# A change to a kernel

A Trainium2 kernel in raw Bass. Each change is traced through the code before it is run; then its result is given, and at the end why.

## The inputs

From the reference program:

~~~python
D_MODEL = 1024
BATCH = 1
SEQ = 256
DEPTH = 2
EPS = 1e-6
BLOCK_Q = 128
D_FF = 2816
GLA_HEADS = 4
GLA_DK = 64
GLA_DV = 128
GLA_GATE_RANK = 16
GLA_GATE_NORMALIZER = 16.0
GLA_CHUNK = 64
FOX_HEADS = 8
FOX_DH = 64
DSA_HEADS = 16
DSA_DH = 64
DSA_LATENT = 256
IDX_HEADS = 8
IDX_DIM = 64
TOPK_MAX = 256
T5_BUCKETS = 32
T5_MAX_DIST = 128
N_EVEN = (DEPTH + 1) // 2
N_ODD = DEPTH // 2
EVEN_SIZES = (GLA_HEADS * GLA_DK, GLA_HEADS * GLA_DK, GLA_HEADS * GLA_DV, GLA_HEADS * GLA_DV, GLA_GATE_RANK,
              FOX_HEADS * FOX_DH, FOX_HEADS * FOX_DH, FOX_HEADS * FOX_DH, FOX_HEADS)
ODD_SIZES = (DSA_HEADS * DSA_DH, DSA_LATENT, IDX_HEADS * IDX_DIM, IDX_DIM, IDX_HEADS)
D_IN_EVEN = sum(EVEN_SIZES)
D_IN_ODD = sum(ODD_SIZES)
EVEN_SPLITS = tuple(int(v) for v in np.cumsum(EVEN_SIZES)[:-1])
ODD_SPLITS = tuple(int(v) for v in np.cumsum(ODD_SIZES)[:-1])
D_MIX_EVEN = GLA_HEADS * GLA_DV + FOX_HEADS * FOX_DH
D_MIX_ODD = DSA_HEADS * DSA_DH
N_HEADS = 8
def setup_inputs(seed=0):
    out = dict(first_inputs(seed))
    for name, value in second_inputs(seed + 1).items():
        if name != "x":
            out[name + "_2"] = value
    return out
def setup_inputs(seed=0):
    import zlib
    import numpy as np
    out = dict(_drawn_inputs(seed))
    spreads = {}
    factors = {'gla_b_gate': 5.069,
     'gla_norm_g': 3.243,
     'mla_kv_norm_g': 8.0,
     'final_norm_g': 2.691,
     'conv_dw_b_2': 7.91,
     'conv_ln_g_2': 26.032,
     'conv_ln_b_2': 24.769}
    for name, (base, spread) in spreads.items():
        noise = np.random.default_rng([zlib.crc32(name.encode()), seed]).standard_normal(out[name].shape)
        drawn = base * np.exp(spread * noise) if base else spread * noise
        out[name] = __import__('jax').numpy.asarray(drawn.astype(out[name].dtype))
    for name, factor in factors.items():
        out[name] = (out[name] * factor).astype(out[name].dtype)
    return out
~~~

## The kernel

This version passes the check below. Parts that the changes do not touch are left out, as marked.

~~~python
import math
from contextlib import ExitStack
import numpy as np
import concourse.bass as bass
from concourse import mybir
ALU = mybir.AluOpType
ACT = mybir.ActivationFunctionType
F32 = mybir.dt.float32
F32R = mybir.dt.float32r
I32 = mybir.dt.int32
P = 128
T = 256
TB = T // P
D = 1024
KT = D // P
# ... lines 16 to 31 left out
CT = CW // P
# ... lines 33 to 36 left out
BIAS_COLS = 384
# ... lines 38 to 43 left out
V_NORM, V_FINAL, V_GLA, V_MLA, V_MIXG, V_MIXB, V_FFNG, V_FFNB = 0, 48, 56, 57, 59, 75, 91, 107
# ... lines 45 to 67 left out
        self.sem, self.first, self.times, self.total = sem, {}, {}, 0
# ... lines 69 to 71 left out
    def at(self, stage, n=None):
        return self.first[stage] + (self.times[stage] if n is None else n)
def shifted(value, turn, per_turn):
    return value if turn is None else turn * per_turn + value
def build(nc, A, out, upto=None):
    ctx = ExitStack()
    def sb(name, shape, dt=F32):
        return ctx.enter_context(nc.sbuf_tensor(name, shape, dt))
    def signal(name):
        return Signal(ctx.enter_context(nc.semaphore(name)))
    STAGES = [("rms", "rms0"), ("ffn", "ffn0"), ("rms", "rms1"), ("even", "even"), ("rms", "rms2"), ("ffn", "ffn1"),
# ... lines 83 to 87 left out
    if upto is not None:
        STAGES = STAGES[:[s for _, s in STAGES].index(upto) + 1]
    KIND = {s: k for k, s in STAGES}
    CHUNKS_OF = {"ffn": 2 * FF_STEPS + 4 * len(DOWN["ffn"]), "sq": FF2_STEPS + 4 * len(DOWN["sq"]), "even": 16, "odd": 11, "mix": 26}
    base, n_chunks = {}, 0
    for kind, s in STAGES:
        base[s] = n_chunks
        n_chunks += CHUNKS_OF.get(kind, 0)
    raw = sb("raw", [P, RING, CHUNK])
    wh = sb("wh", [P, RING, CHUNK], F32R)
    wl = sb("wl", [P, RING, CHUNK], F32R)
    x = sb("x", [P, KT, T])
    xn = sb("xn", [P, KT, T])
# ... lines 101 to 106 stand in the diff
    vecT = sb("vecT", [P, 4, P])
    adaT = sb("adaT", [P, 2, 2, 48])
    fold = sb("fold", [P, 4, 2, KT])
    epsc = sb("epsc", [P, 2])
    early = sb("early", [P, 1])
    bias_rows = nc.dram_tensor("bias_rows", (16, BIAS_COLS), F32)
    nm = sb("nm", [P, 4, 2])
    rs = sb("rs", [P, 4, 2])
    ri = sb("ri", [P, 4, 2])
    cmask = sb("cmask", [P, 384])
    tri = sb("tri", [P, P])
    trib = sb("trib", [P, P], I32)
    wsm = sb("wsm", [P, KT, 136])
    bfox = sb("bfox", [P, 1])
# ... lines 121 to 126 left out
        def __init__(self, at=0):
# ... lines 128 to 147 left out
    glow = c.take(T)
    at_z = c.at
    zs, za, gk = c.take(2 * T), c.take(2 * T), c.take(2 * T)
    fz, fa, fsum = c.take(T), c.take(T), c.take(T)
# ... lines 152 to 169 left out
    kix, wix = c.take(T), c.take(T)
# ... lines 171 to 207 left out
    c = Carver(9 * 1024)
    bt = c.take(16 + 2 * BIAS_COLS)
    xin = c.take(TB * D, "p (b d) -> p b d", b=TB)
    rows = c.take(4 * P, "p (a d) -> p a d", a=4)
# ... lines 212 to 217 stand in the diff
    loaded = [signal(f"loaded{i}") for i in range(RING)]
    hi_made = signal("hi_made")
    lo_made = signal("lo_made")
    chunk_used = signal("chunk_used")
# ... lines 222 to 224 left out
    const_made = signal("const_made")
    setup_pe = signal("setup_pe")
    vec_made = signal("vec_made")
    x_ready = signal("x_ready")
# ... lines 229 to 234 stand in the diff
    xl_made = signal("xl_made")
    right_out = signal("right_out")
    a_made = signal("a_made")
    b_made = signal("b_made")
# ... lines 239 to 247 left out
    gla_act = signal("gla_act")
    gla_dve = signal("gla_dve")
# ... lines 250 to 253 left out
    mla_act = signal("mla_act")
# ... lines 255 to 285 left out
    cen_made = signal("cen_made")
    ln_made = signal("ln_made")
# ... lines 288 to 290 left out
    stored = signal("stored")
    x_ready.plan("in", 4)
    x_of, xstage, heads_of = {}, "in", {}
# ... lines 294 to 300 stand in the diff
                xh_made.plan(s, KT)
                xl_made.plan(s, KT)
            else:
                x_ready.plan(s, KT)
                xstage = s
        if kind == "even":
# ... lines 307 to 309 left out
            x_ready.plan(s, 4)
# ... lines 311 to 319 left out
        if kind == "mod":
            for g in (xn_made, xh_made, xl_made):
                g.plan(s, KT)
        if kind == "mix":
# ... lines 324 to 326 left out
            conv_made.plan(s, CONV_K * 2)
            for g, n in ((rope_pe, 4), (rope_dve, 4), (ao_made, 4), (cln_pe, 2), (cln_act, 3 + CT), (cln_dve, 1 + CT),
                         (xh_made, 1 + 2 + 4), (xl_made, 1 + 2 + 4), (merged, 4), (y_out, 4), (x_ready, 4)):
# ... lines 330 to 336 stand in the diff
            y_out.plan(s, KT)
        if s in heads_of:
            for g in (score_made, ns_made, p_made, pn_made, pt_made, pt_out, pv_made):
# ... lines 340 to 351 left out
    def xr(stage, k):
        src = x_of[stage]
# ... lines 354 to 358 left out
    def vec(tile, row):
        return vecT[:, tile, row:row + 1]
# ... lines 361 to 369 left out
    M_ACT = {n: i + 1 for i, n in enumerate(["small", *(f"wuk{i}" for i in four), "widx",
# ... lines 371 to 435 left out
    def _(sp):
# ... lines 437 to 445 left out
        for name, pattern, row, tile in t0:
            src = A[name].rearrange(pattern, d=P)
            sp.dma_start(rows[row:row + src.shape[0], tile, :], src).then_inc(in_loaded.sem, 16)
        for l in range(2):
            src = A["conv_dw_w_2"][l].rearrange("j (k d) -> (j k) d", d=P)
# ... lines 451 to 461 left out
        def load(c, src, view, turn=None, per_turn=0):
# ... lines 463 to 525 left out
        def sp_odd(s):
            for n, col in enumerate(ODD_COLS):
# ... lines 528 to 531 left out
                if n == 4:
# ... lines 533 to 536 left out
                    src = bass.AP(bias_rows, 0, [[1, P], [BIAS_COLS, 16], [1, T]])
# ... lines 538 to 571 left out
    def _(pool):
# ... lines 573 to 592 left out
        for at in (0, 256):
# ... lines 594 to 635 left out
        def pool_rope():
# ... lines 637 to 639 left out
            for i in range(2):
# ... lines 641 to 644 left out
                src = ang
                for part in TWO_PI:
                    link(pool.tensor_scalar(part_turns, turns, part, None, ALU.mult))
                    link(pool.tensor_tensor(red, src, part_turns, ALU.subtract))
                    src = red
# ... lines 650 to 675 left out
    def _(pe):
# ... lines 677 to 683 left out
        def pe_setup():
            pe.wait_ge(const_made.sem, N_IDENT)
            pe.wait_ge(x_loaded.sem, 16 * TB)
# ... lines 687 to 699 left out
        def pe_table():
            pe.wait_ge(const_made.sem, N_CONST)
            pe.wait_ge(table_loaded.sem, 16 * 2)
            pe.wait_ge(root_made.sem, 1)
            pe.matmul(bank[0][0:16, 0:BIAS_COLS], bt[0:32, 0:16], bt[0:32, 16:16 + BIAS_COLS], start=True,
                      stop=True).then_inc(setup_pe.sem, 1)
        def pe_rms(s):
            pe_stats(s, range(6 if KIND.get(x_of[s]) == "ffn" else 0, KT))
        def pe_stats(s, tiles):
# ... lines 709 to 720 stand in the diff
            per = n_in * STEP_BODY
            def pair(o, k, hi_w, lo_w, halves, start, stop):
                pe.matmul(o[:, 0:T], lo_w, halves[:, 0, :], start=start, stop=False, skip_group_check=True)
                return pe.matmul(o.rearrange("p (h t) -> p h t", h=2), hi_w, halves, start=False, stop=stop, skip_group_check=True)
# ... lines 725 to 773 left out
        def pe_chunk(s, n, c, tokens_out):
# ... lines 775 to 777 left out
            for m in range(2):
                for k in range(KT):
                    o = bank[2 + n % 2][:, m * T:(m + 1) * T]
                    if tokens_out:
                        tok = slice(m * P, (m + 1) * P)
                        col = slice(k * T, (k + 1) * T)
# ... lines 784 to 900 left out
        def pe_even(s, moving):
            c0 = base[s]
            def small():
# ... lines 904 to 910 stand in the diff
                for b in range(TB):
                    o = bank[7][:, b * T:(b + 1) * T]
                    pe.matmul(o, glow[0:16, b * P:(b + 1) * P], wgate[0:16, :], start=True, stop=False)
                    last = pe.matmul(o, ones[0:1, :], bgate[0:1, :], start=False, stop=True)
                last.then_inc(gla_pe.sem, 1)
            def cumulate():
                pe.wait_ge(gla_dve.sem, G_DVE["gk"])
                for m in range(2):
                    for b in range(TB):
# ... lines 920 to 922 left out
            def turn_keys():
                pe.wait_ge(gla_dve.sem, G_DVE["decayed"])
# ... lines 925 to 928 left out
            def scores():
                pe.wait_ge(gla_act.sem, G_ACT["keT"])
# ... lines 931 to 936 left out
            def chunk_states():
                pe.wait_ge(gla_dve.sem, G_DVE["A"])
# ... lines 939 to 960 left out
            def norm():
                pe.wait_ge(gla_act.sem, G_ACT["osq"])
# ... lines 963 to 974 left out
            pe.wait_ge(gla_dve.sem, G_DVE["o"])
            pe.wait_ge(gla_dve.sem, G_DVE["fsum"])
            pe_pairs(s)
            pe_out(s, c0 + 12)
        def pe_odd(s, moving):
            c0 = base[s]
            def turn_wuk():
                pe.wait_ge(mla_loaded.sem, 16)
                for g in range(4):
                    for j in range(4):
                        m = 4 * (g % 2) + j
                        last = pe.transpose(bank[QUAD[g]][:, j * P:(j + 1) * P], wuk[:, m, (g // 2) * P:(g // 2 + 1) * P], ident[:, :])
# ... lines 987 to 993 stand in the diff
                last.then_inc(mla_pe.sem, 1)
            def cnorm():
                pe.wait_ge(mla_act.sem, M_ACT["csq"])
                for l in range(2):
# ... lines 998 to 1005 stand in the diff
                pe.wait_ge(proj_out.sem, proj_out.at(s, 2))
                for h in range(8):
                    pe.wait_ge(mla_act.sem, M_ACT[f"relu{h - 4}"] if h >= 4 else M_ACT["widx"])
                    b = bank[QUAD[h % 4]]
                    for o, qt, kt in ((b[:, 0:P], slice(0, P), slice(0, P)), (b[:, P:384], slice(P, T), slice(0, T))):
                        last = pe.matmul(o, in_slots(O_QI, h)[:, qt], kix[half(h), kt], start=True, stop=True)
                    last.then_inc(mla_pe.sem, 1)
            def keys():
                pe.wait_ge(mla_act.sem, M_ACT["relu7"])
# ... lines 1015 to 1022 left out
            def values():
                pe.wait_ge(wuv_loaded.sem, 16 * 2)
                for g in range(4):
                    pe.wait_ge(mla_act.sem, M_ACT[f"K{g}"])
# ... lines 1027 to 1048 left out
        def pe_mix(s, moving):
# ... lines 1050 to 1078 left out
            for n in range(4):
# ... lines 1080 to 1087 left out
                for m in range(4):
                    for k in range(4):
                        at = slice(k * 512 + m * P, k * 512 + (m + 1) * P)
                        kk = 4 * (n // 2) + k
                        last = three(bank[first + m // 2][:, (m % 2) * T:(m % 2 + 1) * T], wh[:, c % RING, at], wl[:, c % RING, at],
                                     xh[:, kk, :], xl[:, kk, :], start=(k == 0), stop=(k == 3))
                last.then_inc(chunk_used.sem, 1)
            pe_out(s, c0 + 22)
        def pe_ln(s):
# ... lines 1097 to 1104 stand in the diff
                    pe.wait_ge(x_ready.sem, x_ready.at(xstage, k + 1))
                    for b in range(TB):
                        last = pe.transpose(bank[2 * q + b][:, (k % 4) * P:(k % 4 + 1) * P], x[:, k, b * P:(b + 1) * P], ident[:, :])
                last.then_inc(out_made.sem, 1)
        pe_setup()
        moving = None
        for (_, before), (kind, s) in zip([(None, None)] + STAGES, STAGES):
            if kind == "rms":
                pe_rms(s)
                if before == "ffn1":
# ... lines 1115 to 1130 left out
    def _(act):
        def hi(c, turn=None, per_turn=0):
# ... lines 1133 to 1138 left out
            act.activation(wh[:, c % RING, at], raw[:, c % RING, at], ACT.Copy).then_inc(hi_made.sem, 1)
        def act_setup():
            for q in range(4):
                act.wait_ge(setup_pe.sem, q + 1)
                act.activation(x[:, 2 * q:2 * q + 2, :].rearrange("p k t -> p (k t)"), bank[q][:, :], ACT.Copy).then_inc(x_ready.sem, 1)
        def act_table():
            rows8 = bt[0:16, 16 + BIAS_COLS:16 + 2 * BIAS_COLS]
            act.wait_ge(setup_pe.sem, 6)
            act.activation(rows8, bank[0][0:16, 0:BIAS_COLS], ACT.Copy, scale=8.0).then_inc(act_step.sem, 1)
            act.wait_ge(act_step.sem, 1)
            act.dma_start(bias_rows.ap(), rows8).then_inc(bias_stored.sem, 16)
        def act_squares(s, tiles):
            for k in tiles:
                act.wait_ge(x_ready.sem, xr(s, k))
# ... lines 1153 to 1158 stand in the diff
            act_squares(s, range(6 if KIND.get(x_of[s]) == "ffn" else 0, KT))
# ... lines 1160 to 1167 stand in the diff
            for k in range(KT):
                act.wait_ge(xn_made.sem, xn_made.at(s, k + 1))
                act.activation(xh[:, k, :], xn[:, k, :], ACT.Copy).then_inc(xh_made.sem, 1)
            if s == "rms0":
# ... lines 1172 to 1174 left out
        def act_ffn(s):
# ... lines 1176 to 1178 left out
            def step(i, st, turn):
                c = c0 + n_in * st
                mine = slice(2 * i, 2 * i + 2) if turn is None else bass.ds(i * 2, 2)
                if n_in == 1:
                    act.wait_ge(chunk_used.sem, shifted(c + 1, turn, per))
                    first = 2 + 2 * (st % 3)
                    act.activation(qa, psum[:, first:first + 2, T:2 * T], ACT.Copy).then_inc(right_out.sem, 1)
                    hi(c + RING, turn, per)
                    act.wait_ge(h_made.sem, shifted(h_made.at(s, st + 1), turn, STEP_BODY))
                    act.activation(hx[:, mine, 0, :], qh, ACT.Copy).then_inc(hh_made.sem, 1)
# ... lines 1189 to 1192 left out
                act.activation(ra, psum[:, 4:6, T:2 * T], ACT.Copy).then_inc(right_out.sem, 1)
# ... lines 1194 to 1197 left out
                act.activation(rb, psum[:, 6:8, T:2 * T], ACT.Copy).then_inc(right_out.sem, 1)
# ... lines 1199 to 1206 left out
            for g, j, c, _, _ in down_chunks(s):
                if KIND[s] == "sq" and j == len(DOWN["sq"]) - 1:
                    act.wait_ge(chunk_used.sem, c + 1)
                    for m in range(2):
# ... lines 1211 to 1213 left out
                        act.activation(qy[:, k % 4, :], bank[2 * (g % 2) + m][:, 0:T], ACT.Identity,
                                       scale=ada(int(s[2:]), 5, k, 1)).then_inc(y_out.sem, 1)
# ... lines 1216 to 1256 left out
        def act_pairs(s):
# ... lines 1258 to 1266 left out
            def evacuate(h):
                act.wait_ge(pt_made.sem, pt_made.at(s, h + 1))
                act.activation(pt[:, h % 4, :], bank[6 + h % 2][:, 0:384], ACT.Copy).then_inc(pt_out.sem, 1)
            def upper(p):
                act.wait_ge(pv_made.sem, pv_made.at(s, 2 * p + 2))
                act.activation(xh[:, X_TILE[s] + p, :], bank[p % 2][:, 0:T], ACT.Copy).then_inc(xh_made.sem, 1)
# ... lines 1273 to 1280 left out
                    upper(i - 2)
        def act_even(s):
            c0 = base[s]
            act.wait_ge(bias_stored.sem, 16)
# ... lines 1285 to 1291 stand in the diff
            def log_sigmoid():
                act.wait_ge(gla_dve.sem, G_DVE["fabs"])
                link(act.activation(za, za, ACT.Exp, scale=-1.0))
                link(act.activation(fa[32:40, :], fa[32:40, :], ACT.Exp, scale=-1.0))
                act.activation(za, za, ACT.Ln, bias=1.0).then_inc(gla_act.sem, 1)
                act.activation(fa[32:40, :], fa[32:40, :], ACT.Ln, bias=1.0).then_inc(gla_act.sem, 1)
            def cumulated():
                act.wait_ge(gla_pe.sem, G_PE["G"])
                act.activation(gs.rearrange("p m t -> p (m t)"), bank[7][:, :], ACT.Copy).then_inc(gla_act.sem, 1)
            def decays():
                act.wait_ge(gla_act.sem, G_ACT["gs"])
# ... lines 1303 to 1305 left out
                for m in range(2):
                    for ch in range(4):
                        end = (ch + 1) * CH
                        act.activation(eke[:, m, end - CH:end], gs[:, m, end - CH:end], ACT.Exp, scale=-1.0,
                                       bias=gs[:, m, end - 1:end])
                act.activation(egl, gs[:, :, CH - 1::CH], ACT.Exp).then_inc(gla_act.sem, 1)
            def keys():
                act.wait_ge(gla_pe.sem, G_PE["kt"])
                act.activation(keT.rearrange("p b m d -> p (b m d)"), bank[7][:, :], ACT.Copy).then_inc(gla_act.sem, 1)
            def squares():
                act.wait_ge(gla_pe.sem, G_PE["o"])
                act.activation(osq[:, 0:512], bank[6][:, :], ACT.Square)
                act.activation(osq[:, 512:1024], bank[7][:, :], ACT.Square).then_inc(gla_act.sem, 1)
            def norm():
                act.wait_ge(gla_pe.sem, G_PE["ostat"])
                act.activation(oroot[:, 0:512], bank[4][:, :], ACT.Sqrt, scale=1.0 / DV, bias=epsc[:, 0:1])
                act.activation(oroot[:, 512:1024], bank[5][:, :], ACT.Sqrt, scale=1.0 / DV, bias=epsc[:, 0:1]).then_inc(gla_act.sem, 1)
            def halves():
                act.wait_ge(chunk_used.sem, c0 + 12)
                act.wait_ge(gla_dve.sem, G_DVE["o"])
                act.activation(xh[:, 0:4, :].rearrange("p (a b) t -> p a b t", b=2), osq.rearrange("p (b a t) -> p a b t", a=2, b=2),
                               ACT.Copy).then_inc(xh_made.sem, 1)
# ... lines 1328 to 1336 left out
        def act_odd(s):
            c0 = base[s]
            act.wait_ge(ada_summed.sem, ada_summed.at("ffn2"))
            def turn_wuk():
                for g in range(4):
                    act.wait_ge(mla_pe.sem, M_PE[f"wuk{g}"])
# ... lines 1343 to 1350 stand in the diff
            def cnorm():
                act.wait_ge(mla_pe.sem, M_PE["cstat"])
                act.activation(root[:, :], bank[7][:, 0:T], ACT.Sqrt, scale=1.0 / LAT, bias=epsc[:, 0:1]).then_inc(mla_act.sem, 1)
            def index():
                act.wait_ge(mla_pe.sem, M_PE["widx"])
                act.activation(wixT.rearrange("p b h -> p (b h)"), bank[6][:, 0:16], ACT.Copy, scale=8 ** -0.5).then_inc(mla_act.sem, 1)
                for h in range(8):
# ... lines 1358 to 1360 left out
                    act.activation(rl[:, h % 2, :], bank[QUAD[h % 4]][:, 0:384], ACT.Relu, scale=SCALE).then_inc(mla_act.sem, 1)
            def keys():
                for g in range(4):
                    act.wait_ge(mla_pe.sem, M_PE[f"K{g}"])
                    act.activation(KTm[:, 2 * g:2 * g + 2, :].rearrange("p m t -> p (m t)"), bank[QUAD[g]][:, :], ACT.Copy).then_inc(mla_act.sem, 1)
            def values():
                for g in range(4):
                    act.wait_ge(mla_pe.sem, M_PE[f"V{g}"])
                    act.activation(Vm[:, g // 2, (g % 2) * 512:(g % 2 + 1) * 512], bank[QUAD[g]][:, :], ACT.Copy).then_inc(mla_act.sem, 1)
# ... lines 1370 to 1378 left out
        def act_rope():
            for dst, at in ((sinT, 1), (cosT, 3)):
                act.wait_ge(rope_made.sem, at)
                act.activation(dst, red, ACT.Sin).then_inc(rope_made.sem, 1)
        def act_mod(s, before):
            i = MODS.index(s)
            act.wait_ge(fold_made.sem, i // 2 + 1)
            for k in range(KT):
                act.wait_ge(xn_made.sem, xn_made.at(s, k + 1))
                act.activation(xh[:, k, :], xn[:, k, :], ACT.Identity, bias=fold[:, i, 1, k:k + 1]).then_inc(xh_made.sem, 1)
            hi(base[s] + 2)
        def act_ln_bias(s):
            if s == "final":
                return
            l, b = int(s[2]), V_MIXB if s[3] == "a" else V_FFNB
            for k in range(KT):
                act.wait_ge(ln_made.sem, ln_made.at(s, k + 1))
                act.activation(x[:, k, :], x[:, k, :], ACT.Identity, bias=vec(0, b + KT * l + k)).then_inc(x_ready.sem, 1)
        def act_mix(s):
# ... lines 1398 to 1407 left out
            act.activation(xh[:, 0:4, :], ao, ACT.Copy).then_inc(xh_made.sem, 1)
            act.wait_ge(cln_pe.sem, cln_pe.at(s, 1))
            act.activation(cmu, bank[6][:, 0:T], ACT.Copy, scale=1.0 / CW).then_inc(cln_act.sem, 1)
# ... lines 1411 to 1414 left out
            act.activation(root[:, :], bank[7][:, 0:T], ACT.Sqrt, scale=1.0 / CW, bias=epsc[:, 1:2]).then_inc(cln_act.sem, 1)
            for ct in range(CT):
                act.wait_ge(cln_dve.sem, cln_dve.at(s, 2 + ct))
                act.activation(ctmp[:, ct, :], cacc[:, ct, :], ACT.Silu, bias=vec(1, V_CLNB + 4 * l + ct)).then_inc(cln_act.sem, 1)
            for q in range(2):
                act.wait_ge(cln_act.sem, cln_act.at(s, 5 + 2 * q))
                act.activation(xh[:, 4 + 2 * q:6 + 2 * q, :], ctmp[:, 2 * q:2 * q + 2, :], ACT.Copy).then_inc(xh_made.sem, 1)
            hi(c0 + 19 + RING)
            for i in range(4):
# ... lines 1424 to 1426 left out
                act.activation(xh[:, 2 * i:2 * i + 2, :], xn[:, 2 * i:2 * i + 2, :], ACT.Copy).then_inc(xh_made.sem, 1)
# ... lines 1428 to 1430 left out
        def act_scaled(s, c0, l, part):
            for j in range(4):
                act.wait_ge(chunk_used.sem, c0 + j + 1)
                if j >= 2:
                    act.wait_ge(x_ready.sem, x_ready.at(s, j - 1))
                for m in range(2):
                    last = act.activation(yt[:, j % 2, m * T:(m + 1) * T], bank[2 + j % 2][:, m * T:(m + 1) * T], ACT.Identity,
                                          scale=ada(l, part, 2 * j + m, 1))
                last.then_inc(y_out.sem, 1)
# ... lines 1440 to 1452 stand in the diff
            for q in range(2):
                act.wait_ge(out_made.sem, q + 1)
                act.activation(xin[:, 0, q * 512:(q + 1) * 512], bank[2 * q][:, :], ACT.Copy).then_inc(out_copied.sem, 1)
        act_setup()
        for kind, s in STAGES:
            if kind == "rms":
# ... lines 1459 to 1475 left out
    def _(dve):
        def lo(c, turn=None, per_turn=0):
# ... lines 1478 to 1480 left out
            at = wide(c) if turn is None else slice(0, CHUNK)
            dve.tensor_tensor(wl[:, c % RING, at], raw[:, c % RING, at], wh[:, c % RING, at].bitcast(F32), ALU.subtract).then_inc(lo_made.sem, 1)
# ... lines 1483 to 1487 left out
            dve.wait_ge(vec_made.sem, 1)
        def xrest(s, k):
            dve.wait_ge(xh_made.sem, xh_made.at(s, k + 1))
# ... lines 1491 to 1510 stand in the diff
            c0 = base[s]
            per = n_in * STEP_BODY
            def step(i, st, turn):
                c = c0 + n_in * st
                mine = slice(2 * i, 2 * i + 2) if turn is None else bass.ds(i * 2, 2)
                if n_in == 1:
                    first = 2 + 2 * (st % 3)
                    dve.wait_ge(right_out.sem, shifted(right_out.at(s, st + 1), turn, STEP_BODY))
                    dve.tensor_tensor(qa, psum[:, first:first + 2, 0:T], qa, ALU.add).then_inc(a_made.sem, 1)
                    dve.wait_ge(a_made.sem, shifted(a_made.at(s, st + 1), turn, STEP_BODY))
                    dve.scalar_tensor_tensor(out=flat(qh), in0=flat(qa), scalar=0.0, in1=flat(qa), op0=ALU.max,
                                             op1=ALU.mult).then_inc(h_made.sem, 1)
                    lo(c + RING, turn, per)
                    dve.wait_ge(hh_made.sem, shifted(hh_made.at(s, st + 1), turn, STEP_BODY))
                    dve.tensor_tensor(hx[:, mine, 1, :], qh, hx[:, mine, 0, :].bitcast(F32), ALU.subtract).then_inc(hl_made.sem, 1)
# ... lines 1526 to 1529 left out
                dve.tensor_tensor(ra, psum[:, 4:6, 0:T], ra, ALU.add).then_inc(a_made.sem, 1)
                lo(c + RING, turn, per)
                dve.wait_ge(right_out.sem, shifted(right_out.at(s, 2 * st + 2), turn, 2 * STEP_BODY))
                dve.tensor_tensor(rb, psum[:, 6:8, 0:T], rb, ALU.add).then_inc(b_made.sem, 1)
                dve.wait_ge(act_made.sem, shifted(act_made.at(s, st + 1), turn, STEP_BODY))
                dve.wait_ge(b_made.sem, shifted(b_made.at(s, st + 1), turn, STEP_BODY))
                dve.tensor_tensor(fh, fs, rb, ALU.mult).then_inc(h_made.sem, 1)
                lo(c + 1 + RING, turn, per)
                dve.wait_ge(hh_made.sem, shifted(hh_made.at(s, st + 1), turn, STEP_BODY))
                dve.tensor_tensor(hx[:, mine, 1, :], fh, hx[:, mine, 0, :].bitcast(F32), ALU.subtract).then_inc(hl_made.sem, 1)
# ... lines 1540 to 1543 left out
            for g, j, c, _, _ in down_chunks(s):
                if j == len(DOWN[KIND[s]]) - 1:
# ... lines 1546 to 1555 left out
                    for m in range(2):
                        k = 2 * g + m
                        scale = 0.5 if KIND[s] == "ffn" else ada(int(s[2:]), 5, k, 1)
# ... lines 1559 to 1601 left out
        def dve_pairs(s):
# ... lines 1603 to 1620 left out
            def rest(p):
# ... lines 1622 to 1624 left out
                dve.tensor_tensor(xl[:, t, :], bank[p % 2][:, 0:T], xh[:, t, :].bitcast(F32), ALU.subtract).then_inc(xl_made.sem, 1)
# ... lines 1626 to 1634 left out
        def dve_out(s, c0):
            for j in range(4):
                dve.wait_ge(chunk_used.sem, c0 + j + 1)
                xs = x[:, 2 * j:2 * j + 2, :].rearrange("p k t -> p (k t)")
                dve.tensor_tensor(xs, bank[2 + j % 2][:, :], xs, ALU.add).then_inc(x_ready.sem, 1)
                if j < 3:
                    lo(c0 + j + RING)
        def dve_even(s):
            c0 = base[s]
# ... lines 1644 to 1650 stand in the diff
                dve.scalar_tensor_tensor(out=za, in0=zs, scalar=-1.0, in1=zs, op0=ALU.mult, op1=ALU.max).then_inc(gla_dve.sem, 1)
                dve.scalar_tensor_tensor(out=fa[32:40, :], in0=fz[32:40, :], scalar=-1.0, in1=fz[32:40, :], op0=ALU.mult,
                                         op1=ALU.max).then_inc(gla_dve.sem, 1)
            def log_sigmoid():
                dve.wait_ge(gla_act.sem, G_ACT["lnf"])
                dve.scalar_tensor_tensor(out=gk, in0=zs, scalar=0.0, in1=za, op0=ALU.min, op1=ALU.subtract).then_inc(gla_dve.sem, 1)
                link(dve.scalar_tensor_tensor(out=fz[32:40, :], in0=fz[32:40, :], scalar=0.0, in1=fa[32:40, :], op0=ALU.min,
                                              op1=ALU.subtract))
                dve.tensor_tensor_scan(fsum[32:40, :], onesT[32:40, :], fz[32:40, :], 0.0, ALU.mult, ALU.add).then_inc(gla_dve.sem, 1)
            def decayed():
                dve.wait_ge(gla_act.sem, G_ACT["decays"])
# ... lines 1662 to 1665 left out
                dve.tensor_tensor(flat(ke), pj[:, E_K, :], flat(eke), ALU.mult).then_inc(gla_dve.sem, 1)
                dve.wait_ge(gla_dve.sem, G_DVE["decayed"])
                link(dve.memset(AT[:, :, :], 0.0))
            def scores():
# ... lines 1670 to 1674 left out
                last.then_inc(gla_dve.sem, 1)
# ... lines 1676 to 1710 left out
        def dve_odd(s):
# ... lines 1712 to 1744 left out
            def mask():
# ... lines 1746 to 1748 left out
                dve.tensor_tensor(dm, dm, cmask[:, :], ALU.add).then_inc(mla_dve.sem, 1)
# ... lines 1750 to 1757 left out
        def dve_ada(s):
# ... lines 1759 to 1762 left out
            dve.tensor_scalar(adaT[:, l, 1, at], adaT[:, l, 0, at], 1.0, None, ALU.add).then_inc(ada_made.sem, 1)
        def dve_fold(l):
# ... lines 1765 to 1767 left out
            for n, (g, b) in enumerate(norms):
                i = 2 * l + n
                dve.tensor_tensor(fold[:, i, 0, :], vecT[:, 0, g:g + KT], part(3 * n + 1, 1), ALU.mult)
                if b is None:
                    last = dve.tensor_copy(fold[:, i, 1, :], part(3 * n, 0))
                else:
                    link(dve.tensor_tensor(fold[:, i, 1, :], vecT[:, 0, b:b + KT], part(3 * n + 1, 1), ALU.mult))
                    last = dve.tensor_tensor(fold[:, i, 1, :], fold[:, i, 1, :], part(3 * n, 0), ALU.add)
            last.then_inc(fold_made.sem, 1)
# ... lines 1777 to 1795 stand in the diff
                return
            l, g = int(s[2]), V_MIXG if s[3] == "a" else V_FFNG
            for k in range(KT):
                scaled(x, g + KT * l, k).then_inc(ln_made.sem, 1)
        def dve_mix(s):
            l, c0 = int(s[3:]), base[s]
            if s == "mix0":
                dve.wait_ge(ada_summed.sem, ada_summed.at("ffn3"))
            taps = [(j, ct) for j in range(CONV_K) for ct in range(2)]
            def convolve(count):
                for j, ct in taps[:count]:
                    n = j * 2 + ct
                    w, src = vec(2 + l, j * CT + ct), hpad[:, ct, j:j + T]
                    acc = bank[1][:, ct * T:(ct + 1) * T]
                    if j == 0:
                        dve.wait_ge(glu_made.sem, glu_made.at(s))
                        dve.tensor_scalar(acc, src, w, vec(1, V_DWB + 4 * l + ct), ALU.mult, ALU.add).then_inc(conv_made.sem, 1)
                    else:
                        dve.wait_ge(conv_made.sem, conv_made.at(s, n - 1))
                        dve.scalar_tensor_tensor(out=cacc[:, ct, :] if j == CONV_K - 1 else acc, in0=src, scalar=w, in1=acc,
                                                 op0=ALU.mult, op1=ALU.add).then_inc(conv_made.sem, 1)
                del taps[:count]
            def gated():
# ... lines 1819 to 1821 left out
                dve.tensor_tensor(hpad[:, :, CONV_K - 1:], tiles(0), tiles(2), ALU.mult).then_inc(glu_made.sem, 1)
            def rope(first):
                for i in range(2):
# ... lines 1825 to 1831 left out
                    dve.tensor_tensor(split(pm[:, n, :]), split(pm[:, n, :]), t, ALU.add).then_inc(rope_dve.sem, 1)
# ... lines 1833 to 1861 left out
            def merge(n):
                dve.wait_ge(chunk_used.sem, c0 + 20 + n + 1)
                for q in range(2):
# ... lines 1865 to 1867 left out
                    dve.tensor_tensor(m, m, t, ALU.add).then_inc(merged.sem, 1)
                for i in (2 * n, 2 * n + 1):
                    dve.wait_ge(xh_made.sem, xh_made.at(s, 3 + i + 1))
                    at = slice(2 * i, 2 * i + 2)
                    dve.tensor_tensor(xl[:, at, :], xn[:, at, :], xh[:, at, :].bitcast(F32), ALU.subtract).then_inc(xl_made.sem, 1)
# ... lines 1873 to 1875 left out
            for ct in range(CT):
                dve.scalar_tensor_tensor(out=cacc[:, ct, :], in0=cacc[:, ct, :], scalar=vec(1, V_CLNG + 4 * l + ct), in1=rstd[:, :],
                                         op0=ALU.mult, op1=ALU.mult).then_inc(cln_dve.sem, 1)
            for q in range(2):
                dve.wait_ge(xh_made.sem, xh_made.at(s, 2 + q))
                dve.tensor_tensor(xl[:, 4 + 2 * q:6 + 2 * q, :], ctmp[:, 2 * q:2 * q + 2, :],
                                  xh[:, 4 + 2 * q:6 + 2 * q, :].bitcast(F32), ALU.subtract).then_inc(xl_made.sem, 1)
# ... lines 1883 to 1889 left out
            dve.wait_ge(x_ready.sem, x_ready.at(x_of[s]))
            for j in range(4):
                dve.wait_ge(y_out.sem, y_out.at(s, j + 1))
                xs = flat(x[:, 2 * j:2 * j + 2, :])
                dve.scalar_tensor_tensor(out=xs, in0=xs, scalar=ALPHA, in1=yt[:, j % 2, :], op0=ALU.mult, op1=ALU.add).then_inc(x_ready.sem, 1)
# ... lines 1895 to 1906 stand in the diff
        dve_setup()
        lo(0)
        for (_, before), (kind, s) in zip([(None, None)] + STAGES, STAGES):
            if kind == "rms":
                dve_rms(s)
                if before == "ffn1":
                    dve_ada(before)
# ... lines 1914 to 1947 left out
~~~

## The check

Each version is built for the chip and then run in the instruction-level simulator with its race detector on. The run must end, and the outputs must be finite and agree with the reference within bounds. A version can fail by a data race, a semaphore race, a deadlock, NaN or inf, wrong values, a read of memory that it has not written, or a refusal by the build. The simulator fills memory that was never written with NaN and refuses most reads of bytes that still belong to an earlier tile.

## Change 1, to the kernel above

~~~diff
--- before.py
+++ after.py
@@ -101,6 +101,7 @@
     xx = sb("xx", [P, KT, 2, T], F32R)
     xh, xl = xx[:, :, 0, :], xx[:, :, 1, :]
     root = sb("root", [P, T])
+    col = sb("col", [P, 2, TB])
     rstd = sb("rstd", [P, T])
     ident = sb("ident", [P, P])
     ones = sb("ones", [P, P])
@@ -212,6 +213,7 @@
     psum = ctx.enter_context(nc.psum_tensor("bank", [P, 8, 512], F32))
     bank = [psum[:, i, :] for i in range(8)]
     STAT = 6
+    RSTD = bank[STAT][:, T:2 * T]
     ADA_BANK = {"ffn0": 0, "ffn1": 7, "ffn2": 7, "ffn3": 0}
     SCORES = (4, 5, 2, 3)
     QUAD = (0, 1, 4, 5)
@@ -229,6 +231,8 @@
     sq_made = signal("sq_made")
     stat_made = signal("stat_made")
     root_made = signal("root_made")
+    inv_made = signal("inv_made")
+    spread = signal("spread")
     rstd_made = signal("rstd_made")
     xn_made = signal("xn_made")
     xh_made = signal("xh_made")
@@ -294,7 +298,7 @@
     for kind, s in STAGES:
         x_of[s] = xstage
         if kind == "rms":
-            for g, n in ((sq_made, KT), (stat_made, 1), (root_made, 1), (rstd_made, 1)):
+            for g, n in ((sq_made, KT), (stat_made, 1), (root_made, 1), (inv_made, 1), (spread, 1), (rstd_made, int(s == "final"))):
                 g.plan(s, n)
             if s != "final":
                 xn_made.plan(s, KT)
@@ -330,7 +334,7 @@
                 g.plan(s, n)
             xstage = s
         if kind == "ln":
-            for g, n in ((stat_made, 2), (root_made, 2), (cen_made, 4), (sq_made, 4), (rstd_made, 1), (ln_made, KT), (x_ready, KT)):
+            for g, n in ((stat_made, 2), (root_made, 1), (inv_made, 1), (spread, 1), (cen_made, 4), (sq_made, 4), (rstd_made, 1), (ln_made, KT), (x_ready, KT)):
                 g.plan(s, n)
             xstage = s
         if kind == "sq":
@@ -709,12 +713,24 @@
             for k in tiles:
                 if KIND[s] == "rms":
                     pe.wait_ge(sq_made.sem, sq_made.at(s, k + 1))
+                    last = token_sums(k, k == 0, k == KT - 1)
                 else:
                     pe.wait_ge(x_ready.sem, xr(s, k))
-                src = xn if KIND[s] == "rms" else x
-                last = pe.matmul(bank[STAT][:, 0:T], ones[:, :], src[:, k, :], start=(k == 0), stop=(k == KT - 1))
+                    last = pe.matmul(bank[7][:, 0:T], ones[:, :], x[:, k, :], start=(k == 0), stop=(k == KT - 1))
             if tiles[-1] == KT - 1:
                 last.then_inc(stat_made.sem, 1)
+                if KIND[s] == "rms":
+                    pe_spread(s)
+        def token_sums(k, start, stop):
+            for b in range(TB):
+                last = pe.matmul(bank[STAT][:, b:b + 1], xn[:, k, b * P:(b + 1) * P], ones[:, 0:1], start=(start and b == 0), stop=stop,
+                                 skip_group_check=True)
+            return last
+        def pe_spread(s):
+            pe.wait_ge(inv_made.sem, inv_made.at(s))
+            for b in range(TB):
+                last = pe.matmul(RSTD[:, b * P:(b + 1) * P], col[:, 1, b:b + 1].broadcast_to((P, P)), ident[:, :], start=True, stop=True)
+            last.then_inc(spread.sem, 1)
         def pe_ffn(s, moving):
             n_in, steps = ffn_chunks(s)
             c0 = base[s]
@@ -904,7 +920,7 @@
                 pe.wait_ge(wsm_loaded.sem, 16 * 5)
                 for k in range(KT):
                     pe.wait_ge(xn_made.sem, xn_made.at(moving, k + 1))
-                    last = pe.matmul(bank[STAT][0:40, 0:T], wsm[:, k, 0:40], xn[:, k, :], start=(k == 0), stop=(k == KT - 1))
+                    last = pe.matmul(bank[0][0:40, 0:T], wsm[:, k, 0:40], xn[:, k, :], start=(k == 0), stop=(k == KT - 1))
                 last.then_inc(small_made.sem, 1)
             def z():
                 pe.wait_ge(gla_act.sem, G_ACT["glow"])
@@ -987,7 +1003,7 @@
                     last.then_inc(mla_pe.sem, 1)
             def small():
                 pe.wait_ge(wsm_loaded.sem, 16 * 8)
-                for o, cols in ((bank[6][:, 0:T], slice(0, P)), (bank[6][0:8, T:2 * T], slice(P, P + 8))):
+                for o, cols in ((bank[7][:, 0:T], slice(0, P)), (bank[7][0:8, T:2 * T], slice(P, P + 8))):
                     for k in range(KT):
                         pe.wait_ge(xn_made.sem, xn_made.at(moving, k + 1))
                         last = pe.matmul(o, wsm[:, k, cols], xn[:, k, :], start=(k == 0), stop=(k == KT - 1))
@@ -998,8 +1014,8 @@
                     last = pe.matmul(bank[7][:, 0:T], ones[:, :], csq[:, l * T:(l + 1) * T], start=(l == 0), stop=(l == 1))
                 last.then_inc(mla_pe.sem, 1)
             def index():
+                pe.wait_ge(mla_act.sem, M_ACT["small"])
                 pe_ada("ffn2")
-                pe.wait_ge(mla_act.sem, M_ACT["small"])
                 for b in range(TB):
                     last = pe.transpose(bank[6][:, b * 8:(b + 1) * 8], wix[0:8, b * P:(b + 1) * P], ident[0:8, 0:8])
                 last.then_inc(mla_pe.sem, 1)
@@ -1097,8 +1113,9 @@
             pe_stats(s, range(6 if s[3] == "b" else 0, KT))
             for k in range(KT):
                 pe.wait_ge(sq_made.sem, sq_made.at(s, k // 2 + 1))
-                last = pe.matmul(bank[7][:, 0:T], ones[:, :], xn[:, k, :], start=(k == 0), stop=(k == KT - 1))
+                last = token_sums(k, k == 0, k == KT - 1)
             last.then_inc(stat_made.sem, 1)
+            pe_spread(s)
         def pe_store():
             for q in range(2):
                 for k in range(4 * q, 4 * q + 4):
@@ -1153,6 +1170,9 @@
                 act.activation(xn[:, k, :], x[:, k, :], ACT.Square).then_inc(sq_made.sem, 1)
         def fetch(func):
             act.activation(early[:, :], epsc[:, 0:1], func)
+        def act_rstd(s):
+            act.wait_ge(spread.sem, spread.at(s))
+            act.activation(rstd[:, :], RSTD, ACT.Copy).then_inc(rstd_made.sem, 1)
         def act_rms(s):
             if s != "rms0":
                 fetch(ACT.Sqrt)
@@ -1160,8 +1180,9 @@
             if s == "rms0":
                 hi(0)
             act.wait_ge(stat_made.sem, stat_made.at(s))
-            act.activation(root[:, :], bank[STAT][:, 0:T], ACT.Sqrt, scale=1.0 / D, bias=epsc[:, 0:1]).then_inc(root_made.sem, 1)
+            act.activation(col[:, 0, :], bank[STAT][:, 0:TB], ACT.Sqrt, scale=1.0 / D, bias=epsc[:, 0:1]).then_inc(root_made.sem, 1)
             if s == "final":
+                act_rstd(s)
                 return
             if KIND[NEXT[s]] == "ffn":
                 fetch(ACT.Silu)
@@ -1285,7 +1306,7 @@
             act.wait_ge(ada_summed.sem, ada_summed.at("ffn0"))
             def small():
                 act.wait_ge(small_made.sem, 1)
-                act.activation(glow[0:16, :], bank[STAT][0:16, 0:T], ACT.Copy).then_inc(gla_act.sem, 1)
+                act.activation(glow[0:16, :], bank[0][0:16, 0:T], ACT.Copy).then_inc(gla_act.sem, 1)
             def z():
                 act.wait_ge(gla_pe.sem, G_PE["z"])
                 act.activation(zs, bank[7][:, :], ACT.Copy).then_inc(gla_act.sem, 1)
@@ -1343,8 +1364,8 @@
                     act.activation(wukT[:, g // 2, (g % 2) * 512:(g % 2 + 1) * 512], bank[QUAD[g]][:, :], ACT.Copy).then_inc(mla_act.sem, 1)
             def small():
                 act.wait_ge(mla_pe.sem, M_PE["small"])
-                act.activation(kix, bank[6][:, 0:T], ACT.Copy)
-                act.activation(wix[0:8, :], bank[6][0:8, T:2 * T], ACT.Copy).then_inc(mla_act.sem, 1)
+                act.activation(kix, bank[7][:, 0:T], ACT.Copy)
+                act.activation(wix[0:8, :], bank[7][0:8, T:2 * T], ACT.Copy).then_inc(mla_act.sem, 1)
             def csquares():
                 act.wait_ge(proj_out.sem, proj_out.at(s, O_C + 1))
                 act.activation(csq, pj[:, O_C, :], ACT.Square).then_inc(mla_act.sem, 1)
@@ -1440,13 +1461,12 @@
                 if j < 3:
                     hi(c0 + j + RING)
         def act_ln(s):
-            act.wait_ge(stat_made.sem, stat_made.at(s, 1))
-            act.activation(rstd[:, :], bank[6][:, 0:T], ACT.Copy, scale=1.0 / D).then_inc(root_made.sem, 1)
             for q in range(4):
                 act.wait_ge(cen_made.sem, cen_made.at(s, q + 1))
                 act.activation(xn[:, 2 * q:2 * q + 2, :], x[:, 2 * q:2 * q + 2, :], ACT.Square).then_inc(sq_made.sem, 1)
             act.wait_ge(stat_made.sem, stat_made.at(s, 2))
-            act.activation(root[:, :], bank[7][:, 0:T], ACT.Sqrt, scale=1.0 / D, bias=epsc[:, 1:2]).then_inc(root_made.sem, 1)
+            act.activation(col[:, 0, :], bank[STAT][:, 0:TB], ACT.Sqrt, scale=1.0 / D, bias=epsc[:, 1:2]).then_inc(root_made.sem, 1)
+            act_rstd(s)
             if s == STAGES[-1][1]:
                 act_ln_bias(s)
         def act_store():
@@ -1491,20 +1511,20 @@
             dve.tensor_tensor(xl[:, k, :], xn[:, k, :], xh[:, k, :].bitcast(F32), ALU.subtract).then_inc(xl_made.sem, 1)
         def dve_rms(s):
             dve.wait_ge(root_made.sem, root_made.at(s))
-            dve.reciprocal(rstd[:, :], root[:, :]).then_inc(rstd_made.sem, 1)
+            dve.reciprocal(col[:, 1, :], col[:, 0, :]).then_inc(inv_made.sem, 1)
             if s == "final":
                 return
-            dve.wait_ge(rstd_made.sem, rstd_made.at(s))
+            dve.wait_ge(spread.sem, spread.at(s))
             for k in range(KT):
-                scaled(xn, V_NORM + int(s[3:]) * KT, k).then_inc(xn_made.sem, 1)
+                scaled(xn, V_NORM + int(s[3:]) * KT, k, RSTD).then_inc(xn_made.sem, 1)
                 if k >= 1:
                     xrest(s, k - 1)
             xrest(s, KT - 1)
             if s == "rms0":
                 lo(1)
             lo(base[s] + 2)
-        def scaled(dst, gain, k):
-            return dve.scalar_tensor_tensor(out=dst[:, k, :], in0=x[:, k, :], scalar=vec(0, gain + k), in1=rstd[:, :],
+        def scaled(dst, gain, k, rstd=rstd[:, :]):
+            return dve.scalar_tensor_tensor(out=dst[:, k, :], in0=x[:, k, :], scalar=vec(0, gain + k), in1=rstd,
                                             op0=ALU.mult, op1=ALU.mult)
         def dve_ffn(s):
             n_in, steps = ffn_chunks(s)
@@ -1644,7 +1664,7 @@
             dve.wait_ge(ada_summed.sem, ada_summed.at("ffn0"))
             def small():
                 dve.wait_ge(small_made.sem, 1)
-                dve.tensor_scalar(fz[32:40, :], bank[STAT][32:40, 0:T], bfox[32:40, 0:1], None, ALU.add).then_inc(gla_dve.sem, 1)
+                dve.tensor_scalar(fz[32:40, :], bank[0][32:40, 0:T], bfox[32:40, 0:1], None, ALU.add).then_inc(gla_dve.sem, 1)
             def z():
                 dve.wait_ge(gla_dve.sem, G_DVE["fz"])
                 dve.wait_ge(gla_act.sem, G_ACT["z"])
@@ -1777,19 +1797,20 @@
         def dve_mod(s, before):
             i = MODS.index(s)
             dve.wait_ge(fold_made.sem, i // 2 + 1)
-            dve.wait_ge(rstd_made.sem, rstd_made.at(before))
+            dve.wait_ge(spread.sem, spread.at(before))
             def rest(k):
                 dve.wait_ge(xh_made.sem, xh_made.at(s, k + 1))
                 dve.scalar_tensor_tensor(out=xl[:, k, :], in0=xn[:, k, :], scalar=fold[:, i, 1, k:k + 1], in1=xh[:, k, :].bitcast(F32),
                                          op0=ALU.add, op1=ALU.subtract).then_inc(xl_made.sem, 1)
             for k in range(KT):
-                dve.scalar_tensor_tensor(out=xn[:, k, :], in0=x[:, k, :], scalar=fold[:, i, 0, k:k + 1], in1=rstd[:, :],
+                dve.scalar_tensor_tensor(out=xn[:, k, :], in0=x[:, k, :], scalar=fold[:, i, 0, k:k + 1], in1=RSTD,
                                          op0=ALU.mult, op1=ALU.mult).then_inc(xn_made.sem, 1)
                 if k >= 1:
                     rest(k - 1)
             rest(KT - 1)
             lo(base[s] + 2)
         def dve_ln_gain(s):
+            dve.wait_ge(rstd_made.sem, rstd_made.at(s))
             if s == "final":
                 for k in range(KT):
                     scaled(x, V_FINAL, k).then_inc(x_ready.sem, 1)
@@ -1895,12 +1916,13 @@
                 if j < 3:
                     lo(c0 + 22 + j + RING)
         def dve_ln(s):
-            dve.wait_ge(root_made.sem, root_made.at(s, 1))
+            dve.wait_ge(stat_made.sem, stat_made.at(s, 1))
             for q in range(4):
                 xs = x[:, 2 * q:2 * q + 2, :]
-                last = dve.tensor_tensor(xs, xs, rstd[:, :].unsqueeze(1).broadcast_to((P, 2, T)), ALU.subtract).then_inc(cen_made.sem, 1)
-            dve.wait_ge(root_made.sem, root_made.at(s, 2))
-            dve.reciprocal(rstd[:, :], root[:, :]).then_inc(rstd_made.sem, 1)
+                dve.scalar_tensor_tensor(out=xs, in0=bank[7][:, 0:T].unsqueeze(1).broadcast_to((P, 2, T)), scalar=-1.0 / D, in1=xs,
+                                         op0=ALU.mult, op1=ALU.add).then_inc(cen_made.sem, 1)
+            dve.wait_ge(root_made.sem, root_made.at(s))
+            dve.reciprocal(col[:, 1, :], col[:, 0, :]).then_inc(inv_made.sem, 1)
             if s == STAGES[-1][1]:
                 dve.wait_ge(rstd_made.sem, rstd_made.at(s))
                 dve_ln_gain(s)
~~~

### Trace

1. Hunks in order.
 - `col` [128,2,2] is added.
 - `RSTD` names bank 6, columns 256:512.
 - Signals `inv_made` and `spread` are added. Plans change: rms keeps `rstd_made` only for `final`; ln has `root_made` 1, `inv_made` 1, `spread` 1, `rstd_made` 1.
 - `pe_stats`: rms squares go through `token_sums` into bank 6 columns 0:2, and ln sums go to bank 7. `pe_spread` is added.
 - Even `small` moves from bank 6 to bank 0, with its ACT and DVE readers. Odd `small` moves from bank 6 to bank 7, with its ACT readers.
 - In odd `index`, the wait on `small` moves ahead of `pe_ada("ffn2")`.
 - `pe_ln`: squares go through `token_sums`, then the spread.
 - `act_rstd` is added. The ACT Sqrt now works on [128,2], and the ACT mean copy is removed.
 - DVE: reciprocal on `col`. `scaled` takes RSTD in rms, and `dve_mod` reads RSTD. `dve_ln_gain` waits on `rstd_made`. `dve_ln` centres straight from bank 7.

2. Shapes of `token_sums`. The stationary operand `xn[:, k, b*P:(b+1)*P]` is [128 features, 128 tokens] and the moving operand `ones[:, 0:1]` is [128,1]. The output is [128 tokens, 1], so column b holds the sums for tokens 128b..128b+127. Trips:
 - k=0, b=0: start=True clears the bits of bank 6 and overwrites column 0.
 - k=0, b=1: start=False finds a clear bit and overwrites column 1.
 - k=3: both columns accumulate.
 - k=7: stop, then the increment.
 The Trainium skill's page on PSUM states this rule: first_mm clears a whole bank's bits, and a write without it overwrites where the bit is clear. The two groups use disjoint columns. Neither group is reset by a second start, so the sums are right.

3. Does another start in bank 6 fall between tiles 0..5 and 6..7, when the preceding ffn carries the first tiles? The down outputs printed are `bank[2 * (g % 2) + m]`, banks 0 to 3. ln sums use bank 7, while ln squares begin after them. No intruder is printed.

4. Spread. The stationary `col[:, 1, b:b+1].broadcast_to((P, P))` has value col[token] for every output row. With `ident` moving, out[m,n] = col[n]. b=0 fills columns 256:384 and b=1 fills 384:512. Both start; the second clears bits but not data, and nothing accumulates there afterwards. Both operands are fp32 in SBUF, partitions come from dim 0, and the step-0 dimension is a free one. The values match the old broadcast `rstd`.

5. Chain for rms: PE `stat_made`, ACT Sqrt into `col[:,0,:]` with `root_made`, DVE reciprocal with `inv_made`, PE `spread`, DVE reads RSTD. Each wait has one planned increment. PE overwrites bank 6 only after `inv_made`, hence after ACT read columns 0:2. No cycle: none of these waits needs a later instruction of the same engine. `col` is written before its first read, in both halves.

6. Can the next stage's PE writes meet DVE's RSTD reads? In ffn with two chunks, the first goes to banks 4,5 and the second to 6,7. The projection needs all eight moving tiles before it leaves banks 4,5, and `xl_made` for tile 7 follows the last RSTD read on DVE. In sq, `first = 2 + 2 * (st % 3)` reaches bank 6 at step 2. Even and odd chunks use `bank[2 + n % 2]`. Even `small` starts as each xn arrives, and both `small` products are among those moved off bank 6. That danger is shut by the moves.

7. Is bank 0 free for even `small`? Its readers are ACT on rows 0:16 and DVE on rows 32:40, which are different quadrants. The previous ffn down outputs are consumed before x is ready and so before xn. `ADA_BANK["ffn0"]` is also 0, and the call of `pe_ada("ffn0")` is among the lines left out, so its order against `small` cannot be checked. Attention's `bank[p % 2]` comes in `pe_pairs`, after the `G_DVE["o"]` and `fsum` waits, and both imply that the earlier copies ran.

8. Odd bank 7. `small` is read by ACT, whose last copy raises M_ACT "small". `cnorm` writes bank 7 after "csq"; "small" is the first ACT milestone. `pe_ada("ffn2")` now waits on "small". Could that deadlock, since `act_odd` opens with a wait on `ada_summed.at("ffn2")`? It would if `pe_ada` itself raised `ada_summed`. The incrementing line is left out. In the printed code both ACT and DVE hold their stages on this signal, which fits a producer that finishes the ffn-side sums before `pe_ada`, but no printed line proves it. It stays open and is not a finding.

9. ln. PE sums x into bank 7 and raises `stat_made` 1. DVE waits `stat_made.at(s, 1)`, which implies that every x tile was ready. The new operation is bank7 * (-1/1024) + x, so x minus the mean, with one PSUM input and one SBUF input, four times with [128,2,256]. ACT squares after each `cen_made`, and PE `token_sums` goes to bank 6, not the bank that DVE is reading. Then come `stat_made` 2, Sqrt with `epsc[:,1:2]`, reciprocal and spread. The removed ACT wait on `stat_made` 1 is covered by `cen_made`, which DVE raises after it.

10. sq before ln: its early sums now land in bank 7 instead of 6. sq reads banks in pairs `psum[:, first:first + 2]`, so bank 7 is released with bank 6. In mix, ACT's cln read of bank 7 precedes the xh tiles that the final `pe_out` needs, so it precedes x.

11. `rstd` in SBUF: ACT writes it after `spread`, which follows `inv_made` from DVE, so DVE's earlier reads are finished. `dve_ln_gain` waits for `rstd_made`, planned once in ln and once in final. The non-final rms stages plan 0, and the printed `at(before)` in `dve_mod` became `spread`.

12. ACT and DVE in bank 6: after an ln that feeds a mod, `act_rstd` reads RSTD and `dve_mod` reads RSTD, both held only by `spread`. They may overlap. The Trainium skill's page on PSUM counts read against read in one bank and quadrant as a collision on the chip. For the data both are reads, so no value depends on the order. A detector that looks for conflicting writes finds none here, while one that counts shared bank reads would report it. What the check counts is not printed. PE's next write of bank 6 comes after ACT's later xh tiles and DVE's xl tiles.

13. Weighing. The arithmetic, counts and bank moves hold on the printed lines. The riskiest new access is RSTD in bank 6, read tile by tile by DVE; against PE it is closed by the xl waits and the moved `small` products. Open risks are the shared ACT/DVE read after ln, then the unseen ada order. The forecast is a pass, with a bank race as the likeliest alternative.

Verdict before the run: it passes the check (chance of passing: 62 in 100).

### Result

The version failed with a data race.

~~~text
PsumBankConflict: PSUM bank conflict (core 0): Activation READ(bank) and the earlier DVE READ(bank) both use PSUM bank 6, partitions 0-31, and nothing orders them: the earlier instruction is DVE instruction #790 and engine Activation is only synchronized with DVE instructions through #788.
Prior Instruction I-16481 : DVE TensorScalarPtr out=[dt.float32@xn_set+256:[[2048, 128], [1, 256]]] in=[dt.float32@x_set+256:[[2048, 128], [1, 256]], dt.float32@fold_set+1:[[64, 128], [1, 1]], dt.float32@bank_set+3328:[[4096, 128], [1, 256]]] op0=AluOpType.mult reverse0=False op1=AluOpType.mult reverse1=False apply_transpose=False is_tensor_scalar_addr=False is_scalar_tensor_tensor=True is_tensor_tensor_scan=False negate_second_output=False  update:S[xn_made]++1
Current Instruction I-13876 : ACT Activation wait:S[spread]>=7 out=[dt.float32@rstd_set:[[256, 128], [1, 256]]] in=[dt.float32@bank_set+3328:[[4096, 128], [1, 256]], 0, 1, 0] func=ActivationFunctionType.Copy  update:S[rstd_made]++1
  Fil
~~~

## Trying a fix

Step 12 found it. The pair is the copy into `rstd` in `act_rstd`, released at `spread` 7, and DVE #790 in `dve_mod` (`fold_set+1`, hence tile 1). Both read bank 6 from +3328, ordered only by `spread`. DVE must wait for ACT's copy.

~~~diff
--- before.py
+++ after.py
@@ -1798,5 +1798,5 @@
             i = MODS.index(s)
             dve.wait_ge(fold_made.sem, i // 2 + 1)
-            dve.wait_ge(spread.sem, spread.at(before))
+            dve.wait_ge(rstd_made.sem, rstd_made.at(before))
             def rest(k):
                 dve.wait_ge(xh_made.sem, xh_made.at(s, k + 1))
~~~

ACT raises `rstd_made` when its copy of RSTD completes, and that copy waits for `spread`, so one wait orders DVE after both. The counts are planned for `final` and ln, the likely stages before a mod. ACT needs nothing of `dve_mod` before the copy, so no cycle appears. The risk left is a later fault in ln or mix, whose bank order rests partly on left-out lines. Chance of passing: 84 in 100.

The patched version passed the check.

The run confirms that the order from ACT's copy to DVE's reads was what the check missed; no other conflict shows, and the patched version was not run on a chip. It cures the fault, since every `RSTD` read in `dve_mod` now follows the copy. It gives up only the overlap of those reads with the copy. No other printed DVE reader needs this edge: `dve_rms` reads `RSTD` only in stages where ACT makes no copy, and `dve_ln_gain` takes `rstd` from SBUF behind `rstd_made`.

## Why change 1 failed

The deciding rule is on the Trainium skill's PSUM page and in the message: two engines in one bank and quadrant conflict, reads against reads included. The page measured ScalarE-read with VectorE-read raising the error and returning mostly wrong data, so a chip can raise the error and return wrong data when the reads overlap (not run). Before the change `dve_mod` took `rstd` from SBUF behind `rstd_made`, so DVE had no bank read there.

The trace in hindsight. Step 12 found the pair and then discounted it. It placed the pair only after an ln that feeds a mod, and missed that `act_rms` calls `act_rstd` for `final` too. The 48 columns of `V_NORM` make six norms of 8, so the message's count likely puts the fault at `final`, the seventh stage to raise `spread`. The step argued that no value depends on the order of two reads. The PSUM page that it cites says that colliding readers mostly get wrong data.

It said rightly that what the check counts is not printed: the stated failure classes name a data race and do not say whether shared bank reads count as one. The page's rule was still enough reason to ask for an order. The missing edge was visible in the printed `wait_ge` lines.

Step 13 then called DVE's read of `RSTD` the riskiest new access, closed it against PE only, ranked the shared read as open, and forecast a pass. The arithmetic of steps 2 and 4 is not contradicted. The concern left open in step 8 is about lines that the patched version keeps, and that version passed, so it was no deadlock in the simulator.

To carry over. When a broadcast value moves from SBUF to PSUM, list every engine that reads or writes any column of the bank, and find the semaphores that order each pair of different engines in the same bank and quadrant, reads against reads included.
